# A change to a kernel

A Trainium2 kernel in raw Bass. Each change is traced through the code before it is run; then its result is given, and at the end why.

## The inputs

From the reference program:

~~~python
D_MODEL = 2048
BATCH = 1
SEQ = 256
DEPTH = 1
MEM_LEN = 256
HEAD_DIM = 64
RWKV_WIDTH = D_MODEL // 2
RWKV_HEADS = RWKV_WIDTH // HEAD_DIM
DECAY_LORA = max(32, int(round(1.8 * RWKV_WIDTH ** 0.5 / 32)) * 32)
AAA_LORA = max(32, int(round(1.8 * RWKV_WIDTH ** 0.5 / 32)) * 32)
GATE_LORA = max(32, int(round(0.6 * RWKV_WIDTH ** 0.8 / 32)) * 32)
GN_EPS = 64e-5
SWA_WIDTH = D_MODEL - RWKV_WIDTH
SWA_Q_HEADS = SWA_WIDTH // HEAD_DIM
SWA_KV_HEADS = max(1, SWA_Q_HEADS // 8)
SWA_GROUP = SWA_Q_HEADS // SWA_KV_HEADS
WINDOW = 128
BLOCK = 128
ROPE_THETA = 10000.0
SHIFT_COLS = 3 * RWKV_WIDTH + DECAY_LORA + AAA_LORA + GATE_LORA
SWA_COLS = SWA_WIDTH + 2 * SWA_KV_HEADS * HEAD_DIM
IN_COLS = SHIFT_COLS + SWA_COLS
XATTN_HEADS = 4
XATTN_HEAD_DIM = D_MODEL // XATTN_HEADS
D_FF = ((8 * D_MODEL // 3 + 255) // 256) * 256
RMS_EPS = 1e-6
NEG_INF = -1e30
kernel_name = 'hymba_rwkv7_swa_sink_macaron_layer'
~~~

The reference program's inputs, by name, type and shape:

~~~text
x: float32 [1, 256, 2048]
mem: float32 [1, 256, 2048]
f1_norm: float32 [1, 2048]
f1_gate: float32 [1, 2048, 5632]
f1_up: float32 [1, 2048, 5632]
f1_down: float32 [1, 5632, 2048]
mix_norm: float32 [1, 2048]
w_in: float32 [1, 2048, 4640]
b_in_attn: float32 [1, 1280]
rw_mu: float32 [1, 3360]
rw_w0: float32 [1, 1024]
rw_decay_up: float32 [1, 64, 1024]
rw_a0: float32 [1, 1024]
rw_aaa_up: float32 [1, 64, 1024]
rw_gate_up: float32 [1, 160, 1024]
rw_k_k: float32 [1, 1024]
rw_k_a: float32 [1, 1024]
rw_r_k: float32 [1, 16, 64]
rw_lnx_w: float32 [1, 1024]
rw_lnx_b: float32 [1, 1024]
attn_sinks: float32 [1, 16]
w_out: float32 [1, 2048, 2048]
b_out: float32 [1, 2048]
xa_norm: float32 [1, 2048]
mem_norm: float32 [1, 2048]
w_xq: float32 [1, 2048, 2048]
w_xkv: float32 [1, 2048, 4096]
w_xo: float32 [1, 2048, 2048]
f2_norm: float32 [1, 2048]
f2_gate: float32 [1, 2048, 5632]
f2_up: float32 [1, 2048, 5632]
f2_down: float32 [1, 5632, 2048]
final_norm: float32 [2048]
~~~

## The kernel

This version passes the check below. Parts that the changes do not touch are left out, as marked.

~~~python
from contextlib import ExitStack
import numpy as np
import concourse.bass as bass
from concourse import mybir
F32 = mybir.dt.float32
F32R = mybir.dt.float32r
ALU = mybir.AluOpType
ACT = mybir.ActivationFunctionType
AX_X = mybir.AxisListType.X
P = 128
D = 2048
T = 256
KT = D // P
D_FF = 5632
FT = D_FF // P
RMS_EPS = 1e-6
GN_EPS = 64e-5
HD = 64
C = 1024
UN = C // P
LORA_COL = 3 * C
GATE_COL = LORA_COL + 128
TAIL_COL = GATE_COL + 32
Q_COL = GATE_COL + 160
KV_COL = Q_COL + 1024
L = 64
TC = T // L
LEVELS = [2, 4, 8, 16, 32]
DECAY = float(np.exp(-0.5))
COLS = 2 * P
KC = 4
CHUNK = KC * COLS
RING = 4
LEAD = 3
STEPS = D_FF // COLS
PARAMS = [("f1_norm", 16), ("mix_norm", 16), ("mem_norm", 16), ("xa_norm", 16), ("f2_norm", 16), ("final_norm", 16),
          ("b_out", 16), ("b_q", 8), ("b_kv", 2), ("mu", 24), ("mu_lora", 2), ("mu_tail", 1), ("w0", 8), ("a0", 8),
          ("k_k", 8), ("k_a", 8), ("r_k", 8), ("lnx_w", 8), ("lnx_b", 8), ("sinks", 16)]
PCOL = {}
for _n, _k in PARAMS:
    PCOL[_n] = sum(k for _, k in PARAMS[:len(PCOL)])
NPAR = sum(k for _, k in PARAMS)
SWA_CONSTS = [("swap", 128), ("select", 512), ("cos", 256), ("sin", 256), ("band", 384)]
RW_CONSTS = [("stack", 64), ("same_head", 128), ("pair", 128), ("level", 640), ("pair_t", 64), ("before_t", 64),
             ("upto_t", 64)]
def columns(spec):
    at, out = 0, {}
    for n, k in spec:
        out[n] = (at, at + k)
        at += k
    return out, at
# ... lines 52 to 73 left out
    def off(b, row, col):
        return (row // (2 * b) == col // (2 * b)) & (row // b % 2 == 1) & (col // b % 2 == 0)
# ... lines 76 to 83 left out
    def __init__(self):
        self.real = []
    def add(self, pattern, times=1):
        first = len(self.real)
        self.real += list(pattern) * times
        return first
    def count(self, v):
        return sum(self.real[u] for u in range(v % RING, min(v + 1, len(self.real)), RING))
    def uses(self, v, i=0, per=0):
        n = self.count(v)
        if isinstance(i, int) and i == 0:
            return n
        return i * (self.count(v + per) - n) + n
    def missing(self, v):
        return v >= len(self.real) or not self.real[v]
class Blocks:
    def __init__(self):
        self.pair = []
    def add(self, pairs, times=1):
        first = len(self.pair)
        self.pair += list(pairs) * times
        return first
    def before(self, b, i=0, nb=0):
        n = sum(q == self.pair[b] for q in self.pair[:b])
        if isinstance(i, int) and i == 0:
            return n
        return i * (sum(q == self.pair[b] for q in self.pair[:b + nb]) - n) + n
class Own:
    def __init__(self, sem):
        self.sem, self.n, self.i, self.per = sem, 0, 0, 0
    def __call__(self, eng):
        self.n += 1
        eng.wait_ge(self.sem, self.i * self.per + self.n if self.per else self.n)
    def rounds(self, i, per):
        self.i, self.per, self.start = i, per, self.n
    def end(self, rounds):
        assert self.n == self.start + self.per, (self.n - self.start, self.per)
        self.n, self.per = self.start + rounds * self.per, 0
def build(nc, A, out):
    W, B = Weights(), Blocks()
# ... lines 124 to 126 left out
    V_Q, B_Q = W.add(full, 4), B.add([0, 1], 2)
    V_KV, B_KV = W.add(full), B.add([0])
    V_LORA, B_LORA = W.add(full), B.add([1])
    V_TAIL, B_TAIL = W.add([True, True, False, False]), B.add([0])
    V_RKV, B_RKV = W.add(full, 12), B.add([1, 0], 6)
    V_MEM, B_MEM = W.add(full, 16), B.add([1, 0], 8)
    V_OUT, B_OUT = W.add(full, 8), B.add([1, 0], 4)
    V_XQ, B_XQ = W.add(full, 8), B.add([1, 0], 4)
    V_XO, B_XO = W.add(full, 8), B.add([1, 0], 4)
# ... lines 136 to 140 left out
    with ctx:
        def sb(name, shape, dt=F32):
            return ctx.enter_context(nc.sbuf_tensor(name, shape, dt))
        sems = {}
        def S(name):
            if name not in sems:
                sems[name] = ctx.enter_context(nc.semaphore(name))
            return sems[name]
        def need(eng, i, *names):
            for n in names:
                eng.wait_ge(S(n), i + 1)
# ... lines 152 to 168 left out
        HS_AT = KT * T
        M_WORDS = 27632
        at = -(-nc.sbuf_base // 32) * 32
        M = sb("M", [P, M_WORDS])
# ... lines 173 to 188 left out
        WORK = cursor[0]
# ... lines 190 to 205 left out
        Y_SWA = cursor[0]
# ... lines 207 to 213 left out
        rhs = view(1024, UN, P)
        Wx = view(UN * 65, UN, 65)
        Winv = view(512, UN, L)
        cum = view(512, UN, L)
        WL = small[:, 64:72]
# ... lines 219 to 225 left out
        def xview(words, *dims):
            a = X0[0]
            X0[0] += words
            assert X0[0] <= HS_AT
            return M[:, a:a + words].rearrange("p (a b) -> p a b", b=dims[1])
# ... lines 231 to 244 left out
        KX = view(KT * T, KT, T)
        VX = view(2 * D, 2, D)
        QX = view(KT * T, KT, T)
        SX = view(1024, 4, T)
        PX = view(1024, 4, T)
# ... lines 250 to 252 left out
        acc = [ctx.enter_context(nc.psum_tensor(f"acc{p}", [P, 2, 2, T], F32)) for p in range(2)]
        mid = ctx.enter_context(nc.psum_tensor("mid", [P, 4, 512], F32))
# ... lines 255 to 259 left out
        dram_x = nc.dram_tensor("spill_x", (D, T), F32, kind="Internal").ap().rearrange("(t p) n -> p t n", p=P)
        dram_k = nc.dram_tensor("spill_k", (D, T), F32, kind="Internal").ap().rearrange("(t p) n -> p t n", p=P)
        dram_v = nc.dram_tensor("spill_v", (T, D), F32, kind="Internal").ap().rearrange("(t p) n -> p t n", p=P)
        dram_q = nc.dram_tensor("spill_q", (C, T), F32, kind="Internal").ap().rearrange("(t p) n -> p t n", p=P)
# ... lines 264 to 273 left out
        def mem_block(n, c):
            return n in (1, 2), (c * 2, c * 2 + 8, c * 2 + 9, c * 2 + 1, c * 2 + 2)[n]
        def pc(name, k=0):
            a = PCOL[name] + k
            return par[:, bass.ds(a, 1)] if not isinstance(a, int) else par[:, a:a + 1]
        def plain(eng):
            eng.sem_inc(S("passed"), 1)
        def per_unit(name):
            return par[:, PCOL[name]:PCOL[name] + UN].unsqueeze(2).to_broadcast([P, UN, L])
        def rc(name):
            a, b = rwc[name]
            return rwt[:, a:b]
        def sc_(name):
            a, b = swc[name]
            return swt[:, a:b]
        def is_first(i):
            return isinstance(i, int) and i == 0
        def load(sp, v, src, i=0, per=0):
            s, n = v % RING, W.uses(v, i, per)
            if W.count(v) > 1:
                sp.wait_ge(low_ready[s], n - 1)
                if not isinstance(i, int):
                    plain(sp)
            sp.dma_start(raw[:, s, :].rearrange("p (t n) -> p t n", n=src.shape[2]), src).then_inc(raw_landed[s], 16)
# ... lines 298 to 306 left out
        def split_low(dve, v, i=0, per=0):
            if W.missing(v):
                return
            s = v % RING
            dve.wait_ge(high_ready[s], W.uses(v, i, per))
            dve.tensor_tensor(parts[:, s, :, 1, :], raw[:, s, :].rearrange("p (t n) -> p t n", n=COLS),
                              parts[:, s, :, 0, :].bitcast(F32), ALU.subtract).then_inc(low_ready[s], 1)
        def ahead(split, eng, v, chunks, i=0, per=0):
            for j in range(chunks):
                split(eng, v + j + LEAD, i, per)
# ... lines 317 to 342 left out
        def products(pe, b, v, chunks, moving, ready=None, i=0, per=0, nb=0, **kw):
            for j in range(chunks):
                chunk_products(pe, b, v, j, chunks, moving, ready, i, per, nb, **kw)
        def copy_low(act, b, v_last, i=0, per=0):
            p = B.pair[b]
            act.wait_ge(parts_used[v_last % RING], W.uses(v_last, i, per))
            act.activation(low[:, p, :, :], acc[p][:, :, 1, :], ACT.Copy).then_inc(low_copied, 1)
        def add_low(dve, b, i=0, nb=0):
            p = B.pair[b]
            dve.wait_ge(low_copied, b + 1 + i * nb)
            dve.tensor_tensor(total[:, :, :], acc[p][:, :, 0, :], low[:, p, :, :], ALU.add).then_inc(bank_free[p], 1)
            dve.wait_ge(bank_free[p], 2 + B.before(b, i, nb))
        rb = rstd[:, :].unsqueeze(1).to_broadcast([P, 2, T])
        def fill_act(act, norm, gain, blk, src, fill):
            for e in range(2):
                k = 2 * blk + e
                m = act.activation(xs[:, bass.ds(k, 1), 0, :], src[:, bass.ds(k, 1), :], ACT.Copy, scale=pc(gain, k))
            m.then_inc(S("xs_high"), 1)
            if norm != MEM:
                square(act, norm, blk, src)
        def square(act, norm, blk, src):
            act.wait_ge(S("sq_added"), 16 * norm + 2 * blk + 1)
            plain(act)
            act.activation(sq[:, :, :], src[:, bass.ds(2 * blk, 2), :], ACT.Square).then_inc(S("sq_ready"), 1)
        def fill_dve(dve, gain, blk, src, fill):
            dve.wait_ge(S("xs_high"), 8 * fill + blk + 1)
            for e in range(2):
                k = 2 * blk + e
                m = dve.scalar_tensor_tensor(xs[:, bass.ds(k, 1), 1, :], src[:, bass.ds(k, 1), :], pc(gain, k),
                                             xs[:, bass.ds(k, 1), 0, :].bitcast(F32), ALU.mult, ALU.subtract)
            m.then_inc(S("xs_ready"), 1)
        def filled(fill):
            def ready(pe, j):
                pe.wait_ge(S("xs_ready"), 8 * fill + 2 * (j + 1))
            return ready
# ... lines 378 to 388 left out
        def norm_pe(pe, norm):
            pe.wait_ge(S("sq_added"), 16 * norm + 17)
            to = bank[2 if norm == MEM else 0]
            if norm == MEM:
                for e in range(2):
                    pe.matmul(to[:, 256 + e:257 + e], sqacc[:, e * P:(e + 1) * P], ones[:, 0:1],
                              start=True, stop=True)
            pe.matmul(to[:, 0:T], ones[:, :], sqacc[:, :], start=True, stop=True).then_inc(S("ms_ready"), 1)
        def norm_act(act, norm):
            act.wait_ge(S("ms_eps"), norm + 1)
            if norm == MEM:
                act.activation(small[:, 146:148], small[:, 144:146], ACT.Sqrt)
            act.activation(ms[:, :], ms[:, :], ACT.Sqrt).then_inc(S("root_ready"), 1)
# ... lines 402 to 412 left out
        def b_step(b):
            base = B_UP1 if b < B_DOWN1 else B_UP2
            return (b - base) // 2 + 1
        def ffn_act(act, ffn, b0, v0, vend):
            def gate_part(b, v, i=0):
                n = STEPS * ffn + b_step(b) + i
                copy_low(act, b, v + 3, i, 8)
                act.wait_ge(S("gate_ready"), n)
                act.activation(sig[:, :, :], gate[:, :, :], ACT.Sigmoid).then_inc(S("sigmoid_ready"), 1)
# ... lines 422 to 437 left out
            def gate_part(b, i=0):
                add_low(dve, b, i, 2)
                dve.tensor_tensor(gate[:, :, :], total[:, :, :], rb, ALU.mult).then_inc(S("gate_ready"), 1)
# ... lines 441 to 464 left out
        def ffn_pe(pe, ffn, b0, v0, vend, norm, fill):
            products(pe, b0, v0, 4, xs, filled(fill))
            norm_pe(pe, norm)
            with pe.Fori(0, STEPS - 1) as i:
                products(pe, b0 + 1, v0 + 4, 4, xs, None, i, 8, 2)
                products(pe, b0 + 2, v0 + 8, 4, xs, None, i, 8, 2)
            products(pe, b0 + 2 * STEPS - 1, vend - 4, 4, xs)
        def hidden(ffn):
            def ready(pe, j):
                pe.wait_ge(S("hidden_split"), STEPS * ffn + 2 * (j + 1))
            return ready
# ... lines 476 to 500 left out
            def cols(name):
                return A[name].rearrange("(t p) n -> p t n", p=P)
            def piece(w, j, c0):
                return w[:, KC * j:KC * (j + 1), c0:c0 + COLS] if isinstance(c0, int) else \
                    w[:, KC * j:KC * (j + 1), bass.ds(c0, COLS)]
# ... lines 506 to 515 left out
            def square(v, name, c0=0, order=(0, 1, 2, 3)):
                w = cols(name)
                with sp.Fori(0, 8) as i:
                    for j in range(4):
                        load(sp, v + j, piece(w, order[j], i * COLS + c0), i, 4)
# ... lines 521 to 556 left out
        def _(pool):
# ... lines 558 to 575 left out
            for m in (Bh, Kh, Abd, AakT, Pm):
                pool.memset(m, 0.0).then_inc(S("rw_cleared"), 1)
            for p in range(2):
                pool.memset(small[:, 148 + p:149 + p], 0.0).then_inc(kv_spilled[p], 16)
# ... lines 580 to 612 left out
        def rkv_chunk(eng, kind, i, j, n0=0):
            n = n0 + j // 4
            v, b = V_RKV + 4 * n0 + j, B_RKV + n
            if kind == "pe":
                chunk_products(eng, b, v - j % 4, j % 4, 4, xs, None, i, 8, 2)
            elif kind == "act":
                split_high(eng, v + LEAD, i, 8)
                if j % 4 == 3:
                    copy_low(eng, b, v, i, 8)
            else:
                split_low(eng, v + LEAD, i, 8)
                if j % 4 == 3:
                    add_low(eng, b, i, 2)
                    shift_in(eng)
                    for e in range(2):
                        k = i * 4 + 2 * n + e
                        m = eng.scalar_tensor_tensor(rkv[:, bass.ds(k, 1), :], up[:, e:e + 1, :], pc("mu", k),
                                                     shifted[:, e:e + 1, 1:257], ALU.mult, ALU.add)
                    m.then_inc(S("rkv_ready"), 1)
        def shift_in(dve):
            dve.tensor_tensor(shifted[:, :, 1:257], total[:, :, :], rb, ALU.mult).then_inc(S("dve_step"), 1)
            own(dve)
            dve.tensor_tensor(up[:, :, :], shifted[:, :, 0:256], shifted[:, :, 1:257], ALU.subtract)\
               .then_inc(S("dve_step"), 1)
            own(dve)
# ... lines 638 to 663 left out
        XSCALE = float(D // 4) ** -0.5
# ... lines 665 to 680 left out
        def bcast(table):
            return table.unsqueeze(1).to_broadcast([P, UN, L])
        def odd(m, b, e):
            return m.rearrange("p (n two b) -> p n two b", two=2, b=b)[:, :, e, :]
        @block.scalar
        def _(act):
# ... lines 687 to 710 left out
            ahead(split_high, act, V_KV, 4)
            copy_low(act, B_KV, V_KV + 3)
            ahead(split_high, act, V_LORA, 4)
            copy_low(act, B_LORA, V_LORA + 3)
            need(act, 0, "v_turned", "vpad_cleared")
            for g in range(2):
                vp = vpad[:, g, :].rearrange("p (b e n) -> p b e n", b=2, e=2)
                for e in range(2):
                    m = act.activation(vp[:, :, e, e * HD:(e + 1) * HD],
                                       bank[1].rearrange("p (b n) -> p b n", n=P)[:, 0:2, g * HD:(g + 1) * HD],
                                       ACT.Copy)
            m.then_inc(S("vpad_ready"), 1)
            need(act, 0, "k_selected")
            act.activation(kpad, mid[:, 2:4, :].rearrange("p b (u t) -> p (b u) t", t=T), ACT.Copy)\
               .then_inc(S("kpad_ready"), 1)
            ahead(split_high, act, V_TAIL, 4)
            copy_low(act, B_TAIL, V_TAIL + 1)
            need(act, 1, "lora_ready")
            act.activation(lora[0:64, 0, :], lora[0:64, 0, :], ACT.Tanh)
            act.activation(lora[:, 1:3, :], lora[:, 1:3, :], ACT.Sigmoid).then_inc(S("lora_act"), 1)
            act.wait_ge(S("mem_landed"), 16)
            with act.Fori(0, 4) as i:
                for j in range(2):
                    rkv_chunk(act, "act", i, j)
                square(act, MEM, i * 2, x)
                rkv_chunk(act, "act", i, 2)
                need(act, i, "sinks_less_max")
                act.activation(es, es, ACT.Exp).then_inc(S("sink_exp"), 1)
                for h in range(4):
                    act.activation(sc[:, h, 0:128], sc[:, h, 0:128], ACT.Exp, bias=negm[:, h:h + 1],
                                   accum_out=sums[:, h:h + 1])
                    m = act.activation(sc[:, h, 128:384], sc[:, h, 128:384], ACT.Exp, bias=negm[:, 4 + h:5 + h],
                                       accum_out=sums[:, 4 + h:5 + h])
                m.then_inc(S("swa_exp"), 1)
                for j in range(3, 6):
                    rkv_chunk(act, "act", i, j)
                square(act, MEM, i * 2 + 1, x)
                need(act, i, "probs_turned")
                act.activation(pt, mid[:, 0:3, :].rearrange("p b (u t) -> p (b u) t", t=P), ACT.Copy)\
                   .then_inc(S("pt_ready"), 1)
                for j in range(6, 8):
                    rkv_chunk(act, "act", i, j)
            def prepare(n, step):
                if step == 0:
                    ts = bass.ds(n * L, L)
                    if not isinstance(n, int):
                        plain(act)
                    act.activation(tzc, lora[:, 0, ts], ACT.Copy).then_inc(S("tz_copied"), 1)
                    need(act, n, "kk_raw")
                    act.activation(t2, kk, ACT.Square).then_inc(S("kk_sq"), 1)
                if step == 1:
                    need(act, n, "z_decay")
                    act.activation(t1, t1, ACT.Sigmoid).then_inc(S("decay_sig"), 1)
                    need(act, n, "z_a")
                    act.activation(aa, aa, ACT.Sigmoid).then_inc(S("a_ready"), 1)
                    need(act, n, "kk_sum")
                    act.activation(t2, b8[0], ACT.Sqrt).then_inc(S("kk_norm"), 1)
                if step == 2:
                    need(act, n, "cum_ready")
                    act.activation(Wx[:, :, 1:65], cum, ACT.Exp, scale=-DECAY)
                    act.activation(Winv, cum, ACT.Exp, scale=DECAY).then_inc(S("W_ready"), 1)
            def turn(n, *parts):
                for part in parts:
                    dst, src = ((Araw, two[0]), (Bh, two[1]), (Kh, two[0]), (Vc, b8[2]))[part]
                    need(act, n, ("A_prod", "B_turned", "K_turned", "V_turned")[part])
                    act.activation(dst, src, ACT.Copy).then_inc(S(("A_ready", "BT_ready", "KT_ready", "Vc_ready")[part]), 1)
            def scaled_blocks(n, *parts):
                ts = bass.ds(n * L, L)
                if 0 in parts:
                    need(act, n, "a_scaled")
                    halves(act, Abd, rhs[:, :, 0:64], None)
                if 1 in parts:
                    halves(act, Pm, rkv[:, 16:24, ts], "Abd_ready")
            def solve(c, more):
                for n in range(5):
                    act.wait_ge(S("P_done"), c * 5 + n + 1)
                    act.activation(Pm, two[0], ACT.Copy).then_inc(S("P_ready"), 1)
                    if more and n < 3:
                        prepare(c + 1, n)
                    mem(c, n)
            def mem(c, *js):
                for j in js:
                    if isinstance(c, int) and j >= 12:
                        continue
                    mem_chunk(act, "act", c, 1 + j // 4, j % 4)
                    if j % 4 == 1:
                        mem_store(act, c, j // 4)
            def values(*js):
                for j in js:
                    rkv_chunk(act, "act", 0, j, 8)
            def mem_split(g):
                last = V_RKV + 44 + g
                act.wait_ge(parts_used[last % RING], W.uses(last))
                for e in range(2):
                    fill_act(act, MEM, "mem_norm", 2 * g + e, x, FILL_MEM)
            values(0, 1, 2, 3)
            act.wait_ge(S("rw_tables"), 48)
            act.wait_ge(S("y_spilled"), 16)
            prepare(0, 0)
            values(4, 5)
            prepare(0, 1)
            values(6, 7)
            prepare(0, 2)
            values(8, 9, 10)
            act.wait_ge(S("rw_cleared"), 5)
            scaled_blocks(0, 0)
            values(11, 12)
            for g in range(3):
                mem_split(g)
                values(13 + g)
            norm_act(act, MEM)
            mem_split(3)
            act.wait_ge(S("rkv_ready"), 12)
            scaled_blocks(0, 1)
            mem_chunk(act, "act", 0, 0, 0)
            mem_chunk(act, "act", 0, 0, 1)
            turn(0, 0)
            mem_chunk(act, "act", 0, 0, 2)
            turn(0, 1, 2)
            mem_chunk(act, "act", 0, 0, 3)
            turn(0, 3)
            def round_(c, more):
                solve(c, more)
                need(act, c, "R_done")
                act.activation(Rc, b8[0], ACT.Copy).then_inc(S("R_ready"), 1)
                mem(c, 5)
                need(act, c, "U_done")
                act.activation(Uc, b8[1], ACT.Copy).then_inc(S("U_ready"), 1)
                mem(c, 6)
                need(act, c, "y_done")
                act.activation(cum, b8[2], ACT.Copy).then_inc(S("y_copied"), 1)
                mem(c, 7)
                need(act, c, "S_new")
                halves(act, Sbd, Sc, None)
                need(act, c, "y_centred")
                act.activation(t2, t1, ACT.Square).then_inc(S("y_sq"), 1)
                mem(c, 8)
                need(act, c, "y_var")
                act.activation(t2, t2, ACT.Sqrt).then_inc(S("y_root"), 1)
                if more:
                    scaled_blocks(c + 1, 0, 1)
                    mem(c, 9, 10)
                    for part in range(4):
                        turn(c + 1, part)
                        mem(c, 11 + part)
                    mem(c, 15)
                else:
                    mem(c, 9, 10, 11)
            with act.Fori(0, TC - 1) as c:
                round_(c, True)
            round_(TC - 1, False)
            mem_store(act, TC - 1, 3)
            act.wait_ge(S("y_back"), 16)
            for g in range(2):
                act.activation(hs[:, YT0 + 8 + 4 * g:YT0 + 12 + 4 * g, 0, :], y_swa[:, 4 * g:4 * g + 4, :], ACT.Copy)\
                   .then_inc(S("y_high"), 1)
            for g in range(4):
                act.wait_ge(S("y_gated"), g + 1)
                act.activation(hs[:, YT0 + 2 * g:YT0 + 2 * g + 2, 0, :], rkv[:, 2 * g:2 * g + 2, :], ACT.Copy)\
                   .then_inc(S("y_high"), 1)
            with act.Fori(0, 4) as i:
                for u in range(2):
                    ahead(split_high, act, V_OUT + 4 * u, 4, i, 8)
                    resid_act(act, 1, B_OUT + u, V_OUT + 4 * u + 3, 2 * i + u, XA, "xa_norm", FILL_XA, i, 8)
            ahead(split_high, act, V_XQ, 4)
            norm_act(act, XA)
            copy_low(act, B_XQ, V_XQ + 3)
            with act.Fori(0, 3) as i:
                for u in range(1, 3):
                    ahead(split_high, act, V_XQ + 4 * u, 4, i, 8)
                    copy_low(act, B_XQ + u, V_XQ + 4 * u + 3, i, 8)
            ahead(split_high, act, V_XQ + 28, 4)
            copy_low(act, B_XQ + 7, V_XQ + 31)
            def x_exp(h):
                act.wait_ge(S("x_negmax"), h + 1)
                for q in range(2):
                    k = 2 * (h % 2) + q
                    m = act.activation(SX[:, k, :], b2[h % 2][:, q, :], ACT.Exp, scale=XSCALE,
                                       bias=xneg[:, k:k + 1], accum_out=xsum[:, k:k + 1])
                m.then_inc(S("x_exp"), 1)
            def x_out(h):
                act.wait_ge(S("x_turned"), h + 1)
                act.activation(PX[:, 2 * (h % 2):2 * (h % 2) + 2, :], b2[2], ACT.Copy).then_inc(S("x_probs"), 1)
                for g in range(2):
                    act.wait_ge(S("o_done"), 2 * h + g + 1)
                    a = YT0 + 4 * h + 2 * g
                    act.activation(hs[:, a:a + 2, 0, :], b2[3 - g], ACT.Copy).then_inc(S("o_high"), 1)
            x_exp(0)
            for h in range(4):
                if h < 3:
                    x_exp(h + 1)
                x_out(h)
            with act.Fori(0, 4) as i:
                for u in range(2):
                    ahead(split_high, act, V_XO + 4 * u, 4, i, 8)
                    resid_act(act, 2, B_XO + u, V_XO + 4 * u + 3, 2 * i + u, F2, "f2_norm", FILL_F2, i, 8)
            ahead(split_high, act, V_UP2, 4)
            norm_act(act, F2)
            ffn_act(act, 1, B_UP2, V_UP2, V_DOWN2)
            with act.Fori(0, 3) as i:
                for u in range(2):
                    ahead(split_high, act, V_DOWN2 + 12 * u, 12, i, 24)
# ... lines 913 to 918 left out
        def _(dve):
# ... lines 920 to 969 left out
                def rkvs(*js):
                    for j in js:
                        rkv_chunk(dve, "dve", i, j)
# ... lines 973 to 993 left out
                def pair4(s):
                    return s.rearrange("p (a b) -> p a b", b=4)
# ... lines 996 to 1016 left out
            def mem(c, *js):
                for j in js:
                    if not (isinstance(c, int) and j >= 12):
                        mem_chunk(dve, "dve", c, 1 + j // 4, j % 4)
            def prepare(n, step):
                ts = bass.ds(n * L, L)
                kv_ = rkv[:, 8:16, ts]
                if step == 0:
                    dve.tensor_tensor(kk, kv_, per_unit("k_k"), ALU.mult).then_inc(S("kk_raw"), 1)
                    need(dve, n, "lora_z")
                    dve.tensor_tensor(t1, b8[0], per_unit("w0"), ALU.add).then_inc(S("z_decay"), 1)
                    dve.tensor_tensor(aa, b8[1], per_unit("a0"), ALU.add).then_inc(S("z_a"), 1)
                if step == 1:
                    need(dve, n, "decay_sig")
                    for u in range(UN):
                        m = dve.tensor_tensor_scan(cum[:, u, :], t1[:, u, :], t1[:, u, :], 0.0, ALU.add, ALU.max)
                    m.then_inc(S("cum_ready"), 1)
                if step == 2:
                    need(dve, n, "kk_norm")
                    dve.tensor_scalar(t2, t2, 1e-12, None, ALU.max).then_inc(S("dve_step"), 1)
                    own(dve)
                    dve.reciprocal(t2, t2).then_inc(S("dve_step"), 1)
                    own(dve)
                if step == 3:
                    dve.tensor_tensor(kk, kk, t2, ALU.mult)
                    need(dve, n, "a_ready")
                    dve.scalar_tensor_tensor(t1, aa, -1.0, per_unit("k_a"), ALU.add, ALU.mult)\
                       .then_inc(S("dve_step"), 1)
                    own(dve)
                    dve.scalar_tensor_tensor(kv_, t1, 1.0, kv_, ALU.add, ALU.mult).then_inc(S("dve_step"), 1)
                    own(dve)
                if step == 4:
                    dve.tensor_tensor(aa, kk, aa, ALU.mult).then_inc(S("dve_step"), 1)
                    own(dve)
            def scale_a(n):
                ts = bass.ds(n * L, L)
                need(dve, n, "W_ready")
                dve.scalar_tensor_tensor(rhs[:, :, 0:64], kk, -1.0, Wx[:, :, 0:64], ALU.mult, ALU.mult)\
                   .then_inc(S("a_scaled"), 1)
                dve.tensor_tensor(rhs[:, :, 64:128], rkv[:, 0:8, ts], Wx[:, :, 1:65], ALU.mult)
                dve.tensor_copy(WL, Wx[:, :, 64])
            def scale_b(n):
                ts = bass.ds(n * L, L)
                halves(dve, Bh, aa, "B_scaled", scale=Winv)
                halves(dve, Kh, rkv[:, 8:16, ts], "K_scaled", scale=Winv)
            def take_b(n):
                need(dve, n, "B_prod")
                halves(dve, Yi, two[0][:, :, 0:64], "dve_step", mask=rc("pair_t"))
                dve.tensor_tensor(ArbT, two[0][:, :, 64:128], bcast(rc("upto_t")), ALU.mult)\
                   .then_inc(S("Arb_ready"), 1)
                own(dve)
                dve.tensor_tensor(Yi, Yi, ident[:, :].unsqueeze(1).to_broadcast([P, UN, P]), ALU.add)\
                   .then_inc(S("Y_init"), 1)
            def take_k(n):
                need(dve, n, "K_prod")
                halves(dve, AakT, two[1][:, :, 0:64], None, mask=rc("before_t"))
                dve.tensor_tensor(ArkT, two[1][:, :, 64:128], bcast(rc("upto_t")), ALU.mult)\
                   .then_inc(S("Ark_ready"), 1)
            def take_v(n):
                need(dve, n, "Vc_ready")
                halves(dve, Vbd, Vc, None)
            def solve(c, more):
                for n, b in enumerate(LEVELS):
                    dve.wait_ge(S("Y_more"), c * 5 + n + 1)
                    yo = Yi.rearrange("p u (n two b) -> p (u n) two b", two=2, b=b)[:, :, 1, :]
                    dve.tensor_tensor(yo, yo, bank[2].rearrange("p (n b) -> p n b", b=b), ALU.add)\
                       .then_inc(S("Y_level"), 1)
                    if n < 4:
                        dve.wait_ge(S("X_more"), c * 4 + n + 1)
                        xo = Xi.rearrange("p u (n two b) -> p (u n) two b", two=2, b=b)[:, :, 0, :]
                        dve.tensor_tensor(xo, xo, bank[3].rearrange("p (n b) -> p n b", b=b), ALU.add)\
                           .then_inc(S("X_level"), 1)
                    if more:
                        prepare(c + 1, n)
                    mem(c, n)
            def round_(c, more):
                ts = bass.ds(c * L, L)
                rv, kv_, vv = rkv[:, 0:8, ts], rkv[:, 8:16, ts], rkv[:, 16:24, ts]
                solve(c, more)
                mem(c, 5)
                need(dve, c, "U_ready")
                halves(dve, Ubd, Uc, "Ubd_ready")
                dve.tensor_tensor(Rc, rv, kv_, ALU.mult).then_inc(S("dve_step"), 1)
                own(dve)
                dve.tensor_tensor(Rc, Rc, per_unit("r_k"), ALU.mult).then_inc(S("rkr"), 1)
                mem(c, 6)
                need(dve, c, "S_done")
                dve.tensor_tensor(Sc, Sc, b8[3], ALU.add).then_inc(S("S_sum"), 1)
                need(dve, c, "S_sum")
                dve.tensor_tensor(Sc, Sc, WL.unsqueeze(2).to_broadcast([P, UN, L]), ALU.mult).then_inc(S("S_new"), 1)
                mem(c, 7)
                need(dve, c, "y_sum", "y_copied")
                dve.scalar_tensor_tensor(t1, b8[0], -1.0 / HD, cum, ALU.mult, ALU.add).then_inc(S("y_centred"), 1)
                if more:
                    scale_a(c + 1)
                mem(c, 8)
                need(dve, c, "y_sqsum")
                dve.tensor_scalar(t2, b8[1], 1.0 / HD, GN_EPS, ALU.mult, ALU.add).then_inc(S("y_var"), 1)
                need(dve, c, "bonus_sum")
                dve.tensor_tensor(Rc, b8[3], vv, ALU.mult).then_inc(S("bonus"), 1)
                if more:
                    scale_b(c + 1)
                    mem(c, 9)
                    take_b(c + 1)
                    mem(c, 10)
                    take_k(c + 1)
                    mem(c, 11, 12)
                else:
                    mem(c, 9, 10, 11)
                    for g in range(2):
                        need(dve, g, "y_high")
                        t = slice(YT0 + 8 + 4 * g, YT0 + 12 + 4 * g)
                        dve.tensor_tensor(hs[:, t, 1, :], y_swa[:, 4 * g:4 * g + 4, :], hs[:, t, 0, :].bitcast(F32),
                                          ALU.subtract).then_inc(S("y_split"), 1)
                need(dve, c, "y_root")
                dve.reciprocal(t2, t2).then_inc(S("dve_step"), 1)
                own(dve)
                if more:
                    mem(c, 13)
                dve.tensor_tensor(t1, t1, t2, ALU.mult).then_inc(S("dve_step"), 1)
                own(dve)
                dve.tensor_tensor(t1, t1, per_unit("lnx_w"), ALU.mult).then_inc(S("dve_step"), 1)
                own(dve)
                if more:
                    take_v(c + 1)
                    mem(c, 14)
                dve.tensor_tensor(t1, t1, per_unit("lnx_b"), ALU.add).then_inc(S("dve_step"), 1)
                own(dve)
                dve.tensor_tensor(rv, t1, Rc, ALU.add).then_inc(S("chunk_done"), 1)
                if more:
                    mem(c, 15)
                need(dve, c, "chunk_done")
            def values(*js):
                for j in js:
                    rkv_chunk(dve, "dve", 0, j, 8)
            def mem_split(g):
                for e in range(2):
                    fill_dve(dve, "mem_norm", 2 * g + e, x, FILL_MEM)
            values(0, 1, 2, 3)
            dve.wait_ge(S("rw_cleared"), 5)
            dve.wait_ge(S("rw_tables"), 48)
            prepare(0, 0)
            values(4, 5)
            prepare(0, 1)
            values(6, 7)
            prepare(0, 2)
            values(8)
            dve.memset(Wx[:, :, 0:1], 1.0).then_inc(S("rw_cleared"), 1)
            prepare(0, 3)
            values(9)
            prepare(0, 4)
            dve.wait_ge(S("rw_cleared"), 6)
            scale_a(0)
            values(10)
            scale_b(0)
            values(11)
            take_k(0)
            values(12)
            for g in range(3):
                mem_split(g)
                values(13 + g)
            norm_dve(dve, MEM)
            mem_split(3)
            dve.memset(Yi, 0.0).then_inc(S("rw_cleared"), 1)
            mem_chunk(dve, "dve", 0, 0, 0)
            dve.wait_ge(S("rw_cleared"), 7)
            take_b(0)
            mem_chunk(dve, "dve", 0, 0, 1)
            dve.memset(Vbd, 0.0)
            dve.memset(Sbd, 0.0)
            dve.memset(Sc, 0.0).then_inc(S("rw_cleared"), 1)
            mem_chunk(dve, "dve", 0, 0, 2)
            mem_chunk(dve, "dve", 0, 0, 3)
            dve.wait_ge(S("rw_cleared"), 8)
            take_v(0)
            with dve.Fori(0, TC - 1) as c:
                own.rounds(c, 11)
                round_(c, True)
            own.end(TC - 1)
            round_(TC - 1, False)
            for g in range(4):
                need(dve, g, "gate_done")
                dve.tensor_tensor(rkv[:, 2 * g:2 * g + 2, :], rkv[:, 2 * g:2 * g + 2, :], b2[g], ALU.mult)\
                   .then_inc(S("y_gated"), 1)
            for g in range(4):
                need(dve, 2 + g, "y_high")
                t = slice(YT0 + 2 * g, YT0 + 2 * g + 2)
                dve.tensor_tensor(hs[:, t, 1, :], rkv[:, 2 * g:2 * g + 2, :], hs[:, t, 0, :].bitcast(F32),
                                  ALU.subtract).then_inc(S("y_split"), 1)
            dve.wait_ge(S("x_back"), 32)
            with dve.Fori(0, 4) as i:
                for u in range(2):
                    ahead(split_low, dve, V_OUT + 4 * u, 4, i, 8)
                    resid_dve(dve, 1, B_OUT + u, 2 * i + u, "xa_norm", FILL_XA, 1.0, "b_out", i, 2)
            ahead(split_low, dve, V_XQ, 4)
            norm_dve(dve, XA)
            def x_query(b, blk, i=0):
                add_low(dve, b, i, 2)
                dve.tensor_tensor(QX[:, bass.ds(2 * blk, 2), :], total[:, :, :], rb, ALU.mult).then_inc(S("xq_ready"), 1)
            x_query(B_XQ, 0)
            with dve.Fori(0, 3) as i:
                for u in range(1, 3):
                    ahead(split_low, dve, V_XQ + 4 * u, 4, i, 8)
                    x_query(B_XQ + u, 2 * i + u, i)
            ahead(split_low, dve, V_XQ + 28, 4)
            x_query(B_XQ + 7, 7)
            def x_max(h):
                k = 2 * (h % 2)
                dve.wait_ge(S("x_scores"), h + 1)
                dve.reduce_max(xmax[:, k:k + 2], b2[h % 2], AX_X).then_inc(S("dve_step"), 1)
                own(dve)
                dve.tensor_scalar(xneg[:, k:k + 2], xmax[:, k:k + 2], -XSCALE, None, ALU.mult)\
                   .then_inc(S("x_negmax"), 1)
            def x_norm(h):
                k = 2 * (h % 2)
                dve.wait_ge(S("x_exp"), h + 1)
                dve.reciprocal(xrec[:, k:k + 2], xsum[:, k:k + 2]).then_inc(S("dve_step"), 1)
                own(dve)
                dve.tensor_tensor(SX[:, k:k + 2, :], SX[:, k:k + 2, :],
                                  xrec[:, k:k + 2].unsqueeze(2).to_broadcast([P, 2, T]), ALU.mult)\
                   .then_inc(S("x_normed"), 1)
            def x_out(h):
                for g in range(2):
                    need(dve, 2 * h + g, "o_high")
                    a = YT0 + 4 * h + 2 * g
                    dve.tensor_tensor(hs[:, a:a + 2, 1, :], b2[3 - g], hs[:, a:a + 2, 0, :].bitcast(F32),
                                      ALU.subtract).then_inc(S("o_split"), 1)
            x_max(0)
            x_norm(0)
            for h in range(4):
                if h < 3:
                    x_max(h + 1)
                    x_norm(h + 1)
                x_out(h)
            with dve.Fori(0, 4) as i:
                for u in range(2):
                    ahead(split_low, dve, V_XO + 4 * u, 4, i, 8)
                    resid_dve(dve, 2, B_XO + u, 2 * i + u, "f2_norm", FILL_F2, 1.0, None, i, 2)
            ahead(split_low, dve, V_UP2, 4)
            norm_dve(dve, F2)
            ffn_dve(dve, 1, B_UP2, V_UP2, V_DOWN2)
            with dve.Fori(0, 3) as i:
                for u in range(2):
                    ahead(split_low, dve, V_DOWN2 + 12 * u, 12, i, 24)
                    resid_dve(dve, 3, B_DOWN2 + u, 2 * i + u, None, None, 0.5, None, i, 2)
            for u in range(6, 8):
                ahead(split_low, dve, V_DOWN2 + 12 * u, 12)
                resid_dve(dve, 3, B_DOWN2 + u, u, None, None, 0.5)
            norm_dve(dve, FINAL)
            for k in range(KT):
                m = dve.scalar_tensor_tensor(x[:, k, :], x[:, k, :], pc("final_norm", k), rstd[:, :], ALU.mult, ALU.mult)
                if k % 4 == 3:
                    m.then_inc(S("out_ready"), 1)
        @block.tensor
        def _(pe):
# ... lines 1272 to 1310 left out
                def rkvs(*js):
                    for j in js:
                        rkv_chunk(pe, "pe", i, j)
# ... lines 1314 to 1341 left out
            def mem(c, *js):
                for j in js:
                    if not (isinstance(c, int) and j >= 12):
                        mem_chunk(pe, "pe", c, 1 + j // 4, j % 4)
            def units(dst, lhs, rh, name):
                for u in range(UN):
                    m = pe.matmul(dst(u), lhs(u), rh(u), start=True, stop=True)
                m.then_inc(S(name), 1)
            def prepare(n, step):
                if step == 0:
                    need(pe, n, "tz_copied")
                    for h in range(2):
                        rows = slice(64 * h, 64 * h + 64)
                        for u in range(UN):
                            m = pe.matmul(b8[h][:, u, :], daw[rows, u * P:(u + 1) * P], tzc[rows, :],
                                          start=True, stop=True)
                    m.then_inc(S("lora_z"), 1)
                if step == 1:
                    need(pe, n, "kk_sq")
                    pe.matmul(bank[0], rc("same_head"), t2, start=True, stop=True).then_inc(S("kk_sum"), 1)
            def prod_b(n):
                need(pe, n, "B_scaled")
                units(lambda u: two[0][:, u, :], lambda u: Bh[:, u, :], lambda u: rhs[:, u, :], "B_prod")
            def prod_k(n):
                need(pe, n, "K_scaled")
                units(lambda u: two[1][:, u, :], lambda u: Kh[:, u, :], lambda u: rhs[:, u, :], "K_prod")
            def prod_a(n):
                need(pe, n, "Abd_ready", "Arb_ready")
                units(lambda u: two[0][:, u, :], lambda u: Abd[:, u, :], lambda u: Bh[:, u, :], "A_prod")
            def turn_b(n):
                need(pe, n, "Ark_ready")
                for u in range(UN):
                    m = pe.transpose(two[1][:, u, :], Bh[:, u, :], ident[:, :])
                m.then_inc(S("B_turned"), 1)
            def turn_k(n):
                need(pe, n, "A_ready")
                for u in range(UN):
                    m = pe.transpose(two[0][:, u, :], Kh[:, u, :], ident[:, :])
                m.then_inc(S("K_turned"), 1)
            def turn_v(n):
                need(pe, n, "BT_ready")
                units(lambda u: b8[2][:, u, :], lambda u: Pm[:, u, :], lambda u: rc("stack"), "V_turned")
            def solve(c, more):
                need(pe, c, "KT_ready", "Vc_ready", "Y_init")
                for n, b in enumerate(LEVELS):
                    pe.wait_ge(S("Am"), c * 5 + n + 1)
                    if n:
                        pe.wait_ge(S("Y_level"), c * 5 + n)
                        pe.wait_ge(S("X_level"), c * 4 + n)
                    if more and n == 1:
                        need(pe, c + 1, "z_a")
                    if more and n == 2:
                        need(pe, c + 1, "kk_norm")
                    units(lambda u: two[0][:, u, :], lambda u: Am[:, u, :], lambda u: Yi[:, u, :], "P_done")
                    mem_chunk(pe, "pe", c, 1 + n // 4, n % 4, range(0, KC // 2))
                    pe.wait_ge(S("P_ready"), c * 5 + n + 1)
                    units(lambda u: b8[2][:, u, :], lambda u: Xi[:, u, :], lambda u: odd(Pm[:, u, :], b, 1), "Y_more")
                    if n < 4:
                        units(lambda u: b8[3][:, u, :], lambda u: Pm[:, u, :], lambda u: odd(Xi[:, u, :], b, 0),
                              "X_more")
                    if more:
                        prepare(c + 1, n)
                    mem_chunk(pe, "pe", c, 1 + n // 4, n % 4, range(KC // 2, KC))
            def round_(c, more):
                solve(c, more)
                for u in range(UN):
                    pe.matmul(b8[0][:, u, :], Abd[:, u, :], Sc[:, u, :], start=True, stop=False, skip_group_check=True)
                    m = pe.matmul(b8[0][:, u, :], AakT[:, u, :], Vc[:, u, :], start=False, stop=True,
                                  skip_group_check=True)
                m.then_inc(S("R_done"), 1)
                mem(c, 5)
                need(pe, c, "R_ready")
                pe.wait_ge(S("Y_level"), c * 5 + 5)
                units(lambda u: b8[1][:, u, :], lambda u: Yi[:, u, :], lambda u: Rc[:, u, :], "U_done")
                mem(c, 6)
                need(pe, c, "Ubd_ready")
                for u in range(UN):
                    pe.matmul(b8[2][:, u, :], Sbd[:, u, :], rhs[:, u, 64:128], start=True, stop=False,
                              skip_group_check=True)
                    pe.matmul(b8[2][:, u, :], Vbd[:, u, :], ArkT[:, u, :], start=False, stop=False,
                              skip_group_check=True)
                    m = pe.matmul(b8[2][:, u, :], Ubd[:, u, :], ArbT[:, u, :], start=False, stop=True,
                                  skip_group_check=True)
                m.then_inc(S("y_done"), 1)
                for u in range(UN):
                    pe.matmul(b8[3][:, u, :], Bh[:, u, :], Uc[:, u, :], start=True, stop=False, skip_group_check=True)
                    m = pe.matmul(b8[3][:, u, :], Kh[:, u, :], Vc[:, u, :], start=False, stop=True,
                                  skip_group_check=True)
                m.then_inc(S("S_done"), 1)
                mem(c, 7)
                need(pe, c, "y_copied")
                pe.matmul(bank[0], rc("same_head"), cum, start=True, stop=True).then_inc(S("y_sum"), 1)
                need(pe, c, "rkr", "S_sum")
                pe.matmul(bank[3], rc("same_head"), Rc, start=True, stop=True).then_inc(S("bonus_sum"), 1)
                mem(c, 8)
                need(pe, c, "y_sq")
                pe.matmul(bank[1], rc("same_head"), t2, start=True, stop=True).then_inc(S("y_sqsum"), 1)
                if more:
                    mem(c, 9)
                    prod_b(c + 1)
                    mem(c, 10)
                    need(pe, c, "bonus")
                    prod_k(c + 1)
                    mem(c, 11)
                    prod_a(c + 1)
                    mem(c, 12)
                    turn_b(c + 1)
                    mem(c, 13)
                    turn_k(c + 1)
                    mem(c, 14)
                    turn_v(c + 1)
                    mem(c, 15)
                else:
                    mem(c, 9, 10, 11)
            def values(*js):
                for j in js:
                    rkv_chunk(pe, "pe", 0, j, 8)
            values(0, 1, 2, 3)
            pe.wait_ge(S("rw_tables"), 48)
            need(pe, 0, "lora_act")
            prepare(0, 0)
            values(4, 5)
            need(pe, 0, "z_a")
            prepare(0, 1)
            values(6, 7, 8, 9, 10)
            need(pe, 0, "kk_norm")
            pe.wait_ge(S("rw_cleared"), 6)
            prod_k(0)
            prod_b(0)
            values(11, 12)
            need(pe, 0, "Ark_ready")
            norm_pe(pe, MEM)
            values(13, 14, 15)
            mem_chunk(pe, "pe", 0, 0, 0)
            mem_chunk(pe, "pe", 0, 0, 1)
            prod_a(0)
            mem_chunk(pe, "pe", 0, 0, 2)
            pe.wait_ge(S("ms_eps"), MEM + 1)
            turn_b(0)
            turn_k(0)
            mem_chunk(pe, "pe", 0, 0, 3)
            turn_v(0)
            pe.wait_ge(S("rw_cleared"), 8)
            with pe.Fori(0, TC - 1) as c:
                round_(c, True)
            round_(TC - 1, False)
            pe.wait_ge(S("gup_landed"), 32)
            need(pe, 0, "gup_cleared")
            need(pe, TC - 1, "bonus", "y_var")
            for g in range(4):
                for e in range(2):
                    u = 2 * g + e
                    pe.matmul(b2[g][:, e, :], gup[:, 0, u * P:(u + 1) * P], lora[:, 1, :], start=True, stop=False,
                              skip_group_check=True)
                    m = pe.matmul(b2[g][:, e, :], gup[:, 1, u * P:(u + 1) * P], lora[:, 2, :], start=False, stop=True,
                                  skip_group_check=True)
                m.then_inc(S("gate_done"), 1)
            def mixed(pe, j):
                pe.wait_ge(S("y_split"), (1, 2, 4, 6)[j])
            with pe.Fori(0, 4) as i:
                for u in range(2):
                    products(pe, B_OUT + u, V_OUT + 4 * u, 4, hs, mixed, i, 8, 2, first_tile=YT0, order=(2, 3, 0, 1))
            products(pe, B_XQ, V_XQ, 4, xs, filled(FILL_XA))
            norm_pe(pe, XA)
            with pe.Fori(0, 3) as i:
                for u in range(1, 3):
                    products(pe, B_XQ + u, V_XQ + 4 * u, 4, xs, None, i, 8, 2)
            products(pe, B_XQ + 7, V_XQ + 28, 4, xs)
            pe.wait_ge(S("kv_back"), 32)
            def x_scores(h):
                pe.wait_ge(S("xq_ready"), 2 * h + 2)
                if h >= 2:
                    pe.wait_ge(S("x_exp"), h - 1)
                for q in range(2):
                    for t in range(4):
                        m = pe.matmul(b2[h % 2][:, q, :], QX[:, 4 * h + t, q * P:(q + 1) * P], KX[:, 4 * h + t, :],
                                      start=t == 0, stop=t == 3)
                m.then_inc(S("x_scores"), 1)
            def x_out(h):
                pe.wait_ge(S("x_normed"), h + 1)
                if h:
                    pe.wait_ge(S("o_split"), 2 * h)
                for q in range(2):
                    for t in range(2):
                        m = pe.transpose(b2[2][:, t, q * P:(q + 1) * P], SX[:, 2 * (h % 2) + q, t * P:(t + 1) * P],
                                         ident[:, :])
                m.then_inc(S("x_turned"), 1)
                pe.wait_ge(S("x_probs"), h + 1)
                for g in range(2):
                    for e in range(2):
                        a = h * 512 + (2 * g + e) * P
                        for t in range(2):
                            m = pe.matmul(b2[3 - g][:, e, :], VX[:, t, a:a + P], PX[:, 2 * (h % 2) + t, :],
                                          start=t == 0, stop=t == 1)
                    m.then_inc(S("o_done"), 1)
            x_scores(0)
            x_scores(1)
            for h in range(4):
                x_out(h)
                if h < 2:
                    x_scores(h + 2)
            def attended(pe, j):
                pe.wait_ge(S("o_split"), 2 * (j + 1))
            with pe.Fori(0, 4) as i:
                for u in range(2):
                    products(pe, B_XO + u, V_XO + 4 * u, 4, hs, attended, i, 8, 2, first_tile=YT0)
            ffn_pe(pe, 1, B_UP2, V_UP2, V_DOWN2, F2, FILL_F2)
            with pe.Fori(0, 4) as i:
                for u in range(2):
                    products(pe, B_DOWN2 + u, V_DOWN2 + 12 * u, 11, hs, hidden(1), i, 24, 2)
            norm_pe(pe, FINAL)
def kernel(**inputs):
    import numpy as _np
    import concourse.bacc as _bacc
    from concourse import mybir as _mybir
    from concourse.bass_utils import run_bass_kernel_spmd as _run
    nc = _bacc.Bacc("TRN2", target_bir_lowering=False, num_devices=1)
    f = {k: _np.asarray(v) for k, v in inputs.items()}
    arrays, A = {}, {}
    def dram(name, a):
        arrays[name] = _np.ascontiguousarray(a)
        A[name] = nc.dram_tensor(name, a.shape, _mybir.dt.from_np(a.dtype), kind="ExternalInput").ap()
    def tiles(a):
        return a.reshape(-1, P).T
    mu = f["rw_mu"][0]
# ... lines 1567 to 1585 left out
    out = nc.dram_tensor("out_t", (D, T), _mybir.dt.float32, kind="ExternalOutput").ap()
# ... lines 1587 to 1590 left out
~~~

## The check

Each version is built for the chip and then run in the instruction-level simulator with its race detector on. The run must end, and the outputs must be finite and agree with the reference within bounds. A version can fail by a data race, a semaphore race, a deadlock, NaN or inf, wrong values, a read of memory that it has not written, or a refusal by the build. The simulator fills memory that was never written with NaN and refuses most reads of bytes that still belong to an earlier tile.

## Change 1, to the kernel above

~~~diff
--- before.py
+++ after.py
@@ -803,18 +803,19 @@
                 act.wait_ge(parts_used[last % RING], W.uses(last))
                 for e in range(2):
                     fill_act(act, MEM, "mem_norm", 2 * g + e, x, FILL_MEM)
-            values(0, 1, 2, 3)
+            values(0, 1)
             act.wait_ge(S("rw_tables"), 48)
             act.wait_ge(S("y_spilled"), 16)
+            values(2)
             prepare(0, 0)
-            values(4, 5)
+            values(3, 4)
             prepare(0, 1)
+            values(5)
+            prepare(0, 2)
             values(6, 7)
-            prepare(0, 2)
-            values(8, 9, 10)
             act.wait_ge(S("rw_cleared"), 5)
             scaled_blocks(0, 0)
-            values(11, 12)
+            values(8, 9, 10, 11, 12)
             for g in range(3):
                 mem_split(g)
                 values(13 + g)
@@ -1152,26 +1153,24 @@
             def mem_split(g):
                 for e in range(2):
                     fill_dve(dve, "mem_norm", 2 * g + e, x, FILL_MEM)
-            values(0, 1, 2, 3)
-            dve.wait_ge(S("rw_cleared"), 5)
+            values(0, 1, 2)
             dve.wait_ge(S("rw_tables"), 48)
             prepare(0, 0)
-            values(4, 5)
+            values(3, 4)
+            dve.memset(Wx[:, :, 0:1], 1.0).then_inc(S("rw_cleared"), 1)
             prepare(0, 1)
-            values(6, 7)
+            values(5)
             prepare(0, 2)
-            values(8)
-            dve.memset(Wx[:, :, 0:1], 1.0).then_inc(S("rw_cleared"), 1)
+            values(6)
             prepare(0, 3)
-            values(9)
-            prepare(0, 4)
             dve.wait_ge(S("rw_cleared"), 6)
             scale_a(0)
-            values(10)
+            prepare(0, 4)
+            values(7)
             scale_b(0)
-            values(11)
+            values(8)
             take_k(0)
-            values(12)
+            values(9, 10, 11, 12)
             for g in range(3):
                 mem_split(g)
                 values(13 + g)
@@ -1456,19 +1455,19 @@
             def values(*js):
                 for j in js:
                     rkv_chunk(pe, "pe", 0, j, 8)
-            values(0, 1, 2, 3)
+            values(0, 1, 2)
             pe.wait_ge(S("rw_tables"), 48)
             need(pe, 0, "lora_act")
             prepare(0, 0)
-            values(4, 5)
+            values(3, 4)
             need(pe, 0, "z_a")
             prepare(0, 1)
-            values(6, 7, 8, 9, 10)
+            values(5, 6, 7, 8, 9)
             need(pe, 0, "kk_norm")
             pe.wait_ge(S("rw_cleared"), 6)
             prod_k(0)
             prod_b(0)
-            values(11, 12)
+            values(10, 11, 12)
             need(pe, 0, "Ark_ready")
             norm_pe(pe, MEM)
             values(13, 14, 15)
~~~

### Trace

1. Hunks in order.
- ACT: `values` is redistributed. `rw_tables` and `y_spilled` are waited after chunk 1, `prepare(0, 2)` comes before chunks 6 and 7, and `scaled_blocks(0, 0)` follows chunk 7. This touches acc, mid, t1, t2, aa, cum, Wx, Winv and Abd.
- DVE: `dve.wait_ge(S("rw_cleared"), 5)` is deleted. The `Wx[:, :, 0:1]` memset, which increments `rw_cleared`, moves before `prepare(0, 1)`. `scale_a(0)` moves before `prepare(0, 4)`, and the chunks are redistributed.
- PE: chunk 3 moves behind `prepare(0, 0)`, chunk 5 behind `prepare(0, 1)`, and chunk 10 behind `prod_b(0)`.

2. ACT chunk order. `values(j)` calls `split_high(eng, v + LEAD, ...)`, so chunk j splits j+3. With RING = 4 that slot was last held by chunk j-1. The body of `split_high` is left out. ACT chunk 2 splits 5 and should need only PE chunk 1. ACT chunk 5 splits 8 and needs PE chunk 4. Each of 0 to 15 still appears once on ACT: 0,1 / 2 / 3,4 / 5 / 6,7 / 8 to 12 / 13,14,15. DVE has 0 to 2, 3,4, 5, 6, 7, 8, 9 to 12, then 13 to 15. PE has 0 to 2, 3,4, 5 to 9, 10 to 12, 13 to 15. The counts hold.

3. Can the opening hang? ACT `prepare(0, 0)` increments `tz_copied`, then needs `kk_raw`, the first DVE instruction of its own `prepare(0, 0)`. PE then gives `lora_z`, and DVE gives `z_decay` and `z_a`. PE chunks 3 and 4 were split at chunks 0 and 1 on both engines. ACT chunk 3 calls `copy_low`, which needs PE chunk 3, and PE reaches it after `lora_z`. PE `prepare(0, 1)` needs `z_a` and `kk_sq`, both already given. No cycle here.

4. Middle part. ACT step 1 gives `decay_sig`, `a_ready` and, after `kk_sum`, `kk_norm`. DVE step 1 gives `cum_ready`, and ACT chunk 5 and step 2 follow with `W_ready`. DVE steps 2 and 3 have their inputs, and `scale_a` needs `W_ready`. ACT's chunk 7 needs PE chunk 7, which was split at chunk 4. PE chunk 9 was split at chunk 6, which lies before DVE's `rw_cleared` wait, and ACT reaches chunk 6 after step 2. PE block 2 (chunks 8 to 11) reuses the acc pair of block 0, which DVE freed at chunk 3. No cycle.

5. Later part. PE after chunk 9 needs `kk_norm`, `rw_cleared` 6 and `K_scaled`. DVE gives `K_scaled` in `scale_b(0)` after chunk 7, whose `add_low` needs ACT's chunk 7, before ACT's `a_scaled` need. DVE chunk 8 needs the high part of chunk 11 from ACT chunk 8, which follows `a_scaled`, and that is already given. `take_k` then needs `K_prod`, and PE has reached it. PE chunk 10 was split at chunk 7. PE chunk 12 was split at chunk 9, after `take_k` on DVE. Block 3's pair was freed at DVE chunk 7. The order drains.

6. Does `scale_a` before step 4 read changed data? `scale_a` reads `kk`, Wx and `rkv[:, 0:8]`. Step 4 writes only `aa = kk * aa`. `kk` was written in step 3 by `dve.tensor_tensor(kk, kk, t2, ALU.mult)`, and two incremented instructions with `own(dve)` follow it before `scale_a`. `scale_b` reads `aa` after step 4's `own`. Column 0 of Wx comes from the memset, and DVE's wait for 6 covers it. Values close.

7. The mid banks. `b8[0]` and `b8[1]` are read by DVE before `z_a`. PE's `bank[0]` product waits for that, and ACT reads it before `kk_norm`. `prod_b` into `two[0]` waits for `kk_norm`. `prod_k` into `two[1]` precedes `take_k`, and `norm_pe(pe, MEM)` into `bank[2]` waits for `Ark_ready`. These close.

8. `rw_cleared` itself. Pool: `for m in (Bh, Kh, Abd, AakT, Pm): pool.memset(m, 0.0).then_inc(S("rw_cleared"), 1)`, giving five increments. DVE adds the sixth with the Wx memset. In the passing code DVE waits for 5 before that memset. At that time only Pool has incremented, so value 5 means all five Pool clears, and the sixth is ordered after them. After the change that wait is gone.

9. What then orders DVE's increment after Pool's? DVE's waits before it are `rw_tables` 48, `lora_z` (through PE from `tz_copied`, through ACT from `y_spilled` 16) and the chunk waits. None of these names the clears. Who issues the rw_tables and y spill DMAs is in left-out lines, so an indirect order through them cannot be excluded; no printed line gives one. The Trainium skill describes engines as running in parallel and synchronizing only through semaphores.

10. Who waits for 5? ACT: `act.wait_ge(S("rw_cleared"), 5)` before `scaled_blocks(0, 0)`. One schedule has Pool finishing Bh, Kh, Abd, AakT and DVE finishing Wx. The value is then 5 and ACT passes with Pm not cleared. Another schedule has all five from Pool. So different increments can meet the same wait.

11. Does that expose data? `scaled_blocks` first does `need(act, n, "a_scaled")`, and `scale_a(0)` follows DVE's wait for 6, where all six increments are in. So Abd is written only after every clear, and PE's products follow its own wait for 6. Bh and Kh are written after DVE's 6. Zeros are therefore safe, and numbers would be right. The ambiguity of the wait for 5 remains as a semaphore fault.

12. Did the deleted wait also guard reuse of memory? DVE's early writes to `kk`, `aa` and Wx lie in `view` regions, whose bases are left out. Pool's waits before its clears are left out too, so whether earlier attention buffers there are still read cannot be settled. It is a possible data race only.

13. Weighing. Deadlock, values and PSUM order close. The firmest finding is ACT's wait for 5 on a semaphore now incremented by Pool and DVE with no printed order between them. A data race on reused memory ranks below it. A left-out chain that orders the Pool clears before the DVE memset would close ACT's wait for 5. The forecast is a semaphore race on `rw_cleared`.

Verdict before the run: it fails with a semaphore race (chance of passing: 30 in 100).

### Result

The version failed with a data race.

~~~text
RaceCondition: Single-core race (core 0)
READ(M) without proper synchronization with prior op WRITE(M) which is DVE instruction #669, but this READ is only synchronized with DVE instructions through #668.
Prior Instruction I-3517 : DVE TensorScalarPtr out=[dt.float32@M_set:R[DVE_tmp_3515][[27632, 128], [1, 256]]] in=[dt.float32@up_set:[[512, 128], [1, 256]], dt.float32@par_set:R[DVE_tmp_3522][[221, 128], [1, 1]], dt.float32@M_set+25993:[[27632, 128], [1, 256]]] op0=AluOpType.mult reverse0=False op1=AluOpType.add reverse1=False apply_transpose=False is_tensor_scalar_addr=False is_scalar_tensor_tensor=True is_tensor_tensor_scan=False negate_second_output=False 
Current Instruction I-3548 : DVE TensorTensor wait:S[rw_tables]>=48 out=[dt.float32@M_set+15744:[[27632, 128], [1, 512]]] in=[dt.float32@M_set+6144:[[27632, 128], [256, 8], [1, 64]], dt.float32@par_set+165:[[221, 128], [1, 8], [0, 64]]] op=AluOpType.mult  update:S[kk_raw]++1
~~~

## Trying a fix

DVE I-3548 is `prepare(0, 0)`'s first product, into `kk` at M+15744; it reads `rkv[:, 8:16, ts]` at M+6144. Prior I-3517, DVE #669, is the `rkv_chunk` write with a register offset; its input M+25993 is `shifted` for e = 0, so it comes from the `Fori`. DVE has waited only through #668, the subtract before it. Formerly chunk 3's `add_low` and `own` waits intervened; `values(0, 1, 2)` contains only `split_low`. The loop gives `rkv_ready` 4 × 2 = 8; values give 4 more, matching ACT's wait for 12. DVE must wait for 8 before the read, which keeps chunk 3 late. Trace steps 10 and 13 name a second missing order: ACT's `rw_cleared` wait for 5 races with DVE's increment. Waiting for 6 counts every contributor without restoring DVE's deleted wait.

~~~diff
--- before.py
+++ after.py
@@ -814,5 +814,5 @@
             prepare(0, 2)
             values(6, 7)
-            act.wait_ge(S("rw_cleared"), 5)
+            act.wait_ge(S("rw_cleared"), 6)
             scaled_blocks(0, 0)
             values(8, 9, 10, 11, 12)
@@ -1156,4 +1156,5 @@
             values(0, 1, 2)
             dve.wait_ge(S("rw_tables"), 48)
+            dve.wait_ge(S("rkv_ready"), 8)
             prepare(0, 0)
             values(3, 4)
~~~

The count of 8 covers both loop writes of the last pair, and the ninth increment is issued after the wait. ACT's count of 6 includes Pool's five and DVE's one; the seventh follows DVE's own wait for 6. Both counts are reachable: the loop gives `rkv_ready` 8, and DVE writes the Wx column, with its increment of `rw_cleared`, before `prepare(0, 1)`. The remaining risk is reuse of M in left-out views; ACT's `y_spilled` wait before chunk 2 likely orders DVE behind it. Chance of passing: 84 in 100.

The patched version passed the check.

The run confirms that the patched version passes; it was not run on a chip. The `rkv_ready` wait cures the reported fault for the check and keeps chunk 3 late. The first hunk was not tested alone: "races with DVE's increment" guesses at left-out lines, which may order Pool's clears. By the printed lines DVE's increment is already ordered before ACT's wait, through `cum_ready`, so what the wait for 5 can miss is Pool's fifth clear. The hunk holds ACT no later than before: `scaled_blocks(0, 0)` first needs `a_scaled`, which follows DVE's own wait for 6.

## Why change 1 failed

What decides the case is the checker's rule behind its message: a DVE read needs a wait or an explicit drain that covers the earlier write, also on the same engine. Chunk 3's self-waits had supplied it.

The Trainium skill's VectorE page says that DRAIN does not make such a read safe, but that one intervening DVE op removed the staleness measured. Three `split_low` subtractions follow the loop's last write, so a chip is likely unharmed; not run.

On a chip. Only the checker objects to this; by the code and the pages no harm to the result on a chip follows (not run).

The trace in hindsight. The race is missing from it. Step 3 holds as a check for a hang, but no step asked which wait covers the loop's writes to `kv_`, the input of the `kk_raw` product. Step 6 traced the inputs of `scale_a` and `scale_b`, and not those of the `kk_raw` product. Step 2 counted chunks without asking which waits moved with chunk 3.

Steps 10 and 11 called the `rw_cleared` wait for 5 ambiguous and a semaphore fault, and step 13 ranked it first. Step 10's second schedule, "all five from Pool", cannot be the whole count at that wait: ACT has by then waited for `cum_ready`, which DVE gives after its memset. The failing run reported a data race instead, and the patched version waits for 6. So the printed runs do not show that the wait for 5 was a fault, and a left-out order may close it, as steps 9 and 13 allowed. Step 12 suspected reuse of memory with Pool's accesses, and not this DVE pair.

To carry over. When a chunk that contains `own(dve)` or `bank_free` waits moves behind a DVE reader, list the earlier DVE writes that those waits covered and that the reader reads, and find another wait that covers each before the read.
